# A change to a kernel

A Trainium2 kernel in Tile for eight cores. Each change is traced through the code before it is run; then its result is given, and at the end why.

## The inputs

From the reference program:

~~~python
D_MODEL = 1024
BATCH = 1
SEQ = 512
DEPTH = 1
GRID_W = 64
CTX_LEN = 256
NA_HEAD_DIM = 64
N_NA_HEADS = (D_MODEL // 2) // NA_HEAD_DIM
NA_WIDTH = N_NA_HEADS * NA_HEAD_DIM
NA_WIN_H = 8
NA_WIN_W = 16
NA_QBLOCK_W = 16
NA_KSPAN_W = NA_QBLOCK_W + NA_WIN_W
ROPE_BASE = 10000.0
HG_DK = 128
HG_DV = 128
N_HG_HEADS = (D_MODEL // 2) // HG_DV
HG_KEY_WIDTH = N_HG_HEADS * HG_DK
HG_WIDTH = N_HG_HEADS * HG_DV
HG_CHUNK = 32
MIX_WIDTH = NA_WIDTH + HG_WIDTH
IN_COLS = 3 * NA_WIDTH + 3 * HG_KEY_WIDTH + 2 * HG_WIDTH
N_EXPERTS = 16
EC_CAPACITY_FACTOR = 2
D_EXPERT = ((8 * D_MODEL // 3 + 63) // 64) * 64
RMS_EPS = 1e-6
kernel_name = 'hybrid_na_hgrn2_ec_diffusion_block'
_drawn_inputs = setup_float32
def setup_float32(seed: int = 0) -> dict:
    key = jax.random.key(0)
    ks = jax.random.split(key, 19)
    nrm = jax.random.normal
    d = D_MODEL
    f32 = jnp.float32
    return {
        'x': nrm(ks[0], (BATCH, SEQ, d), f32),
        'c': nrm(ks[1], (BATCH, d), f32),
        'ctx': nrm(ks[2], (BATCH, CTX_LEN, d), f32),
        'c_ctx': nrm(ks[3], (d,), f32),
        'w_mod': 0.5 * d ** -0.5 * nrm(ks[4], (DEPTH, d, 6 * d), f32),
        'b_mod': 0.01 * nrm(ks[5], (DEPTH, 6 * d), f32),
        'g_pre1': 1.0 + 0.05 * nrm(ks[6], (DEPTH, d), f32),
        'g_post1': 1.0 + 0.05 * nrm(ks[7], (DEPTH, d), f32),
        'g_pre2': 1.0 + 0.05 * nrm(ks[8], (DEPTH, d), f32),
        'g_post2': 1.0 + 0.05 * nrm(ks[9], (DEPTH, d), f32),
        'w_in': d ** -0.5 * nrm(ks[10], (DEPTH, d, IN_COLS), f32),
        'w_out': MIX_WIDTH ** -0.5 * nrm(ks[11], (DEPTH, MIX_WIDTH, d), f32),
        'na_rpb': 0.1 * nrm(ks[12], (DEPTH, N_NA_HEADS, 2 * NA_WIN_H - 1, 2 * NA_WIN_W - 1), f32),
        'hg_lb_logits': 0.5 * nrm(ks[13], (DEPTH + 1, HG_KEY_WIDTH), f32),
        'hg_norm': 1.0 + 0.05 * nrm(ks[14], (DEPTH, HG_DV), f32),
        'w_router': d ** -0.5 * nrm(ks[15], (DEPTH, d, N_EXPERTS), f32),
        'w_gate': d ** -0.5 * nrm(ks[16], (DEPTH, N_EXPERTS, d, D_EXPERT), f32),
        'w_up': d ** -0.5 * nrm(ks[17], (DEPTH, N_EXPERTS, d, D_EXPERT), f32),
        'w_down': D_EXPERT ** -0.5 * nrm(ks[18], (DEPTH, N_EXPERTS, D_EXPERT, d), f32),
    }
def setup_float32(seed=0):
    import zlib
    import numpy as np
    out = dict(_drawn_inputs(seed))
    spreads = {}
    factors = {'g_post2': 3.807, 'na_rpb': 3.149}
    for name, (base, spread) in spreads.items():
        noise = np.random.default_rng([zlib.crc32(name.encode()), seed]).standard_normal(out[name].shape)
        drawn = base * np.exp(spread * noise) if base else spread * noise
        out[name] = jnp.asarray(drawn.astype(out[name].dtype))
    for name, factor in factors.items():
        out[name] = (out[name] * factor).astype(out[name].dtype)
    return out
def setup_inputs():
    return {k: jnp.asarray(v).astype(jnp.bfloat16) for k, v in setup_float32(0).items()}
~~~

## The kernel

This version passes the check below. Parts that the changes do not touch are left out, as marked.

~~~python
from contextlib import ExitStack
import numpy as np
from concourse import mybir, bass
F32 = mybir.dt.float32
BF = mybir.dt.bfloat16
F16 = mybir.dt.float16
F32R = mybir.dt.float32r
U8 = mybir.dt.uint8
ACT = mybir.ActivationFunctionType
OP = mybir.AluOpType
AX = mybir.AxisListType
ALL8 = [list(range(8))]
CORES = ("core_a", "core_b", "hbm")
SZ = {F32: 4, BF: 2, F16: 2}
EPS = 1e-6
DEXP = 2752
def input_shard_spec():
    return {
        "w_gate": (None, CORES, None, None),
        "w_up": (None, CORES, None, None),
        "w_down": (None, CORES, None, None),
        "na_rpb": (None, CORES, None, None),
    }
def _tables():
# ... lines 25 to 46 left out
    A = np.concatenate([np.ascontiguousarray(h).view(np.float32), cs.reshape(128, 144),
                        np.tile(np.arange(64, dtype=np.float32), (128, 1))], 1)
    sel = np.zeros((8, 48, 258), np.float16)
# ... lines 50 to 56 left out
    def __init__(self, base, size):
        self.base, self.end, self.cur = base, base + size, base
    def take(self, n):
        n = (n + 31) // 32 * 32
        o = self.cur
        self.cur += n
        assert self.cur <= self.end, f"region over by {self.cur - self.end}"
        return o
def kernel(tc, ins, outs):
    nc = tc.nc
    T = {k: nc.inline_tensor(v, name="tbl_" + k) for k, v in _tables().items()}
    with tc.sbuf_pool(name="main", bufs=1) as M, \
         tc.psum_pool(name="pa", bufs=4) as PA, tc.psum_pool(name="pb", bufs=2) as PB:
        with tc.manual_schedule():
            _body(tc, nc, ins, outs, T, M, PA, PB)
def _body(tc, nc, ins, outs, T, M, PA, PB):
    sy, sc, ve, gp, pe = nc.sync, nc.scalar, nc.vector, nc.gpsimd, nc.tensor
    KB = 1024
    RP = Region(0, 29 * KB)
    LT = Region(29 * KB, 25 * KB)
# ... lines 77 to 81 left out
    def sb(reg, shape, dt, name, off=None):
        n = int(np.prod(shape[1:])) * SZ[dt]
        cnt[0] += 1
        return M.tile(shape, dt, name=f"{name}_{cnt[0]}", offset=reg.take(n) if off is None else off)
    def psa(dt=F32):
        return PA.tile([128, 2048 // SZ[dt]], dt, name="psa", tag="a")
    def psb():
        return PB.tile([128, 1024], F32, name="psb", tag="b")
    stack = ExitStack()
    def open_block(aps, n, stream):
        cc = stack.enter_context(tc.collective(replica_groups=ALL8, shared_outs=aps, sems=n, stream=stream))
        left = list(cc.sems)
        def send(out, in_, pat, kind, sizes=None):
            recv = left.pop(0)
            inc = cc.remote_dma_broadcast_einops(out, in_, remote_sem=recv, sizes=sizes, **{kind: pat})
            cc.wait_inc(recv, inc, acquire=[out])
        return send
# ... lines 99 to 102 left out
    AF = sb(RP, [48, 4, 8, 16], BF, "AF")
    CO = [sb(RP, [128, 4, 64], BF, f"CO{e}") for e in range(2)]
    Hoff = LT.take(8 * KB)
    H = sb(None, [128, 4, 1024], BF, "H", off=Hoff)
    exchange = open_block([m1[:], m2[:], sgr[64:128], ct[:], AF[:], H[:], CO[0][:], CO[1][:]], 9, None)
    pid = nc.partition_id()
    sc.preload_act_table(ACT.Sigmoid)
    ccT = sb(RP, [128, 2, 8], BF, "ccT")
    sc.dma_start(out=ccT[:, 0, :], in_=ins["c"][0].rearrange("(p k) -> p k", k=8))
    sc.dma_start(out=ccT[:, 1, :], in_=ins["c_ctx"].rearrange("(p k) -> p k", k=8))
    wm1 = sb(E1, [128, 8, 256], BF, "wm1")
    xt = sb(E1, [128, 6, 1024], BF, "xt")
# ... lines 115 to 118 left out
    def load(out, in_, eng=sy):
        d = eng.dma_start(out=out, in_=in_)
        if len(early) >= 4:
            tc.add_manual_dep(d.ins, early[-4].ins.name,
                              mybir.DependencyInfo(mybir.DependencyClass.Sync, mybir.DependencyReason.DATA), reason="throttle")
        early.append(d)
        return d
# ... lines 126 to 128 left out
    sc.dma_start(out=tA[:], in_=T["A"][:])
    vecs = [(vst[i * 8:i * 8 + 8, :], ins[n][0].rearrange("(k p) -> k p", p=128)) for i, n in enumerate(("g_pre1", "g_post1", "g_pre2", "g_post2"))]
    vecs += [(vst[32:80, :], ins["b_mod"][0].rearrange("(k p) -> k p", p=128)),
             (vst[80:82, :], ins["hg_lb_logits"][:, bass.ds((pid // 2) * 128, 128)]),
             (vst[82:83, 64:128], ins["hg_norm"][:, bass.ds((pid % 2) * 64, 64)])]
    for i in range(6):
        load(xt[:, i], xv[:, i] if i < 4 else cv[:, i - 4])
        if i == 1:
            load(wm1[:], wmod[:, :, bass.ds(pid * 256, 256)])
        if i >= 2:
            for o_, i_ in vecs[(i - 2) * 2:(i - 1) * 2]:
                sy.dma_start(out=o_, in_=i_)
    tAh = tA[:, 0:288].bitcast(F16)
    id16, rot = tAh[:, 0:128], tAh[:, 128:256]
    cmask = tAh[:, 256:512].rearrange("p (t n) -> p t n", t=2)
    namask = tAh[:, 512:576]
    rope = tA[:, 288:432].rearrange("p (t n) -> p t n", t=2)
    iota = tA[:, 432:496]
    win = ins["w_in"][0].rearrange("(k p) f -> p k f", p=128)
    def wslice(name, pieces):
        w = sb(E1, [128, 8, sum(n for _, n in pieces)], BF, name)
        o = 0
        for col, n in pieces:
            load(w[:, :, o:o + n], win[:, :, bass.ds(col, n)])
            o += n
        return w
    hh = pid // 2
    wzf = wslice("wzf", [(hh * 128 + 2048, 128)])
    wzb = wslice("wzb", [(hh * 128 + 2560, 128)])
    L = 640
    rz = nc.dram_tensor("rpb_skew", [64, L], BF)
    rzoff = E2.cur
    rzs = sb(E2, [64, L], BF, "rzs")
    gp.memset(rzs[:], 0.0)
    load(rzs[:, 80:80 + 465], ins["na_rpb"][0].rearrange("o a b -> o (a b)").broadcast_to([64, 465]))
    wqh = wslice("wqh", [(hh * 128 + 1536, 128)])
    wqk = wslice("wqk", [(pid * 64, 64), (pid * 64 + 512, 64)])
    load(rz[:], rzs[:])
    wvi = wslice("wvi", [(pid * 64 + 1024, 64), (pid * 64 + 3072, 64)])
    wg = wslice("wg", [(pid * 64 + 3584, 64)])
    wm2 = sb(E1, [128, 8, 512], BF, "wm2")
    load(wm2[:], wmod[:, :, bass.ds(pid * 512 + 2048, 512)])
    TTb = sb(E2, [128, 480], BF, "TTb")
    for a in range(2):
        load(TTb[a * 64:a * 64 + 64, 0:467], bass.AP(rz, 80 + (1 - a) * 31 + 15, [[L - 1, 64], [1, 467]]))
    xo = sb(LT, [128, 512], BF, "xo")
    for h in range(2):
        load(xo[h * 64:h * 64 + 64], ins["x"][0][bass.ds(pid * 64, 64), h * 512:(h + 1) * 512])
    sel = sb(RP, [48, 258], F16, "sel")
    load(sel[:], T["sel"][bass.ds(pid, 1)].rearrange("o p n -> (o p) n"))
    wrb = sb(RP, [128, 8, 16], BF, "wrb")
    load(wrb[:], ins["w_router"][0].rearrange("(k p) e -> p k e", p=128))
    tB = sb(RP, [128, 256], F32, "tB")
    id32, pair = tB[:, 0:128], tB[:, 128:256]
    woff = RP.cur
    wo = sb(RP, [128, 8, 1024], BF, "wo")
    slots = [W1.take(8 * KB) for _ in range(2)]
    slots += [B1 + i * 8 * KB for i in (0, 1, 2, 3, 7, 8, 9, 12, 10, 11, 13, 6, 14, 4, 5)]
    wtiles, prev, si, upos = {}, [], [0], [0]
    DEPTH = 4
    def stream(out, in_):
        d = sy.dma_start(out=out, in_=in_)
        if len(prev) >= DEPTH:
            tc.add_manual_dep(d.ins, prev[-DEPTH].ins.name,
                              mybir.DependencyInfo(mybir.DependencyClass.Sync, mybir.DependencyReason.DATA), reason="throttle")
        prev.append(d)
    def wtile(shape, name):
        o = slots[si[0] % len(slots)]
        si[0] += 1
        return sb(None, shape, BF, name, off=o)
    half = [(0, 8), (8, 16), (16, 24)]
    DCH = [[(h * 512, 512, k) for h in range(2) for k in half],
           [(0, 512, k) for k in half] + [(512, 512, (16, 24)), (512, 256, (0, 16)), (768, 256, (0, 16))]]
    units = []
# ... lines 203 to 206 left out
    def load_unit():
        e, kind, c = units[upos[0]]
        upos[0] += 1
        if kind in "gu":
            n = 512 if c < 4 else 352
            src = ins["w_gate" if kind == "g" else "w_up"][0, e].rearrange("(k p) f -> p k f", p=128)
            col = c * 512 if c < 5 else 2048 + 352
            t = wtile([128, 8, n], f"w{kind}{e}{c}")
            st = 2 if c < 4 else 4
            for k in range(0, 8, st):
                stream(t[:, k:k + st, :], src[:, k:k + st, col:col + n])
        else:
            src = ins["w_down"][0, e]
            c0, n, (k0, k1) = DCH[e][c]
            kk = k1 - k0
            t = wtile([128, kk, n], f"wd{e}{c}")
            cuts = [0, 2, 4, 6, 8] if n == 512 and k0 < 16 else [0, 4, 8] if k0 == 16 else [0, 4, 8, 12, 16] if c == 4 else [0, 4, 8, 12, 14, 16]
            for a, b_ in zip(cuts, cuts[1:]):
                p = 128 if k0 < 16 else 88
                r = (k0 + a) * 128 if k0 < 16 else 2048 + a * 88
                stream(t[0:p, a:b_, :], src[r:r + (b_ - a) * p, c0:c0 + n].rearrange("(n p) d -> p n d", p=p))
        wtiles[(e, kind, c)] = t
    def load_upto(n):
        while upos[0] < min(n, len(units)):
            load_unit()
    load_upto(1)
    for h in range(2):
        load(wo[h * 64:(h + 1) * 64], ins["w_out"][0][h * 512:(h + 1) * 512].rearrange("(r p) d -> p r d", p=64))
    load_upto(2)
    ve.tensor_copy(id32, id16)
    ve.tensor_copy(pair, id16)
    ve.tensor_tensor(out=pair[0:64, 64:128], in0=id16[0:64, 64:128], in1=id16[0:64, 0:64], op=OP.add)
    ve.tensor_tensor(out=pair[64:128, 0:64], in0=id16[64:128, 0:64], in1=id16[64:128, 64:128], op=OP.add)
# ... lines 240 to 249 left out
    KG = [sb(RP, [128, 4, 4, 4], F32, f"KG{d}") for d in range(2)]
# ... lines 251 to 255 left out
    for d in range(2):
        gp.memset(KG[d][:], 1.0)
        gp.memset(kp[d][:], 0.0)
    def warm(ap, n):
        for _ in range(n):
            pe.matmul(ap, lhsT=id16, rhs=tAh[:, 256:256 + ap.shape[-1]], start=True, stop=True)
    sil = sb(RP, [128, 2, 8], F32, "sil")
    sc.activation(sil[:], ccT[:], ACT.Sigmoid)
    ve.tensor_tensor(out=sil[:], in0=sil[:], in1=ccT[:], op=OP.mult)
    shl = sb(RP, [128, 8, 4], F16, "shl")
    shv = shl[:].rearrange("p k (v h) -> p v k h", h=2)
    ve.tensor_copy(shv[:, :, :, 0], sil[:])
    ve.tensor_tensor(out=shv[:, :, :, 1], in0=sil[:], in1=shv[:, :, :, 0], op=OP.subtract)
    pm = psa()
    for t in range(2):
        for k in range(8):
            pe.matmul(pm[:, t * 4:t * 4 + 4], lhsT=wm1[:, k, t * 128:(t + 1) * 128], rhs=shl[:, k, :], start=k == 0, stop=k == 7)
    m1s = sb(RP, [128, 4], F32, "m1s")
    ve.tensor_reduce(out=m1s[:], in_=pm[:, 0:8].rearrange("p (a h) -> p a h", h=2), op=OP.add, axis=AX.X)
    exchange(m1[:], m1s[:], "R p f -> S p R f", "repeat")
    zps = [psb(), psb()]
    warm(zps[0][:, 768:1024], 24)
    ss = sb(RP, [128, 6], F32, "ss")
    rs = sb(RP, [128, 6], F32, "rs")
    assert E1.cur <= B1 + 36 * KB
    xh = sb(None, [128, 6, 1024], F16, "xh", off=B1 + 36 * KB)
    def stat_act(i):
        sc.activation(xh[:, i], xt[:, i], ACT.Square, accum_out=ss[:, i:i + 1])
    def stat_dve(i):
        ve.scalar_tensor_tensor(out=xh[:, i], in0=xt[:, i], scalar=1.0, in1=xt[:, i], op0=OP.mult, op1=OP.mult, accum_out=ss[:, i:i + 1])
    def rstd(a, b):
        ve.tensor_scalar(out=rs[:, a:b], in0=ss[:, a:b], scalar1=1.0 / 1024, scalar2=EPS, op0=OP.mult, op1=OP.add)
        gp.tensor_tensor(out=rs[:, a:b], in0=rs[:, a:b], in1=mhalf[:, a:b], op=OP.pow)
    def xscale(i):
        ve.tensor_scalar(out=xh[:, i], in0=xt[:, i], scalar1=rs[:, i:i + 1], scalar2=None, op0=OP.mult)
    for i in (0, 2, 4):
        stat_act(i)
        stat_dve(i + 1)
    idb = sb(RP, [128, 128], BF, "idb")
    ve.tensor_copy(idb[:], id16)
    rstd(0, 6)
    pv = psa(BF)
    pe.transpose(pv[:, 0:96], vst[:], idb[0:96, 0:96])
    warm(zps[0][:, 768:1024], 14)
    vec = sb(RP, [128, 96], F32, "vec")
    ve.tensor_copy(vec[:], pv[:, 0:96])
    lbv = sb(RP, [128, 3], F32, "lbv")
    ve.tensor_scalar(out=lbv[:, 0:1], in0=vec[:, 80:81], scalar1=vec[:, 81:82], scalar2=None, op0=OP.subtract)
    sc.activation(lbv[:, 0:1], lbv[:, 0:1], ACT.Sigmoid)
    ve.tensor_scalar(out=lbv[:, 1:2], in0=lbv[:, 0:1], scalar1=-1.0, scalar2=1.0, op0=OP.mult, op1=OP.add)
    ve.tensor_scalar(out=lbv[:, 2:3], in0=lbv[:, 0:1], scalar1=1.0, scalar2=-1.0, op0=OP.mult, op1=OP.add)
    m1j = m1[:].rearrange("p r (t v) -> p (r t) v", v=2)
    AB = sb(RP, [128, 2, 2, 8], F32, "AB")
    for v in range(2):
        ve.scalar_tensor_tensor(out=AB[:, 0, v, :], in0=m1j[:, 8:16, v], scalar=1.0, in1=vec[:, 40:48], op0=OP.add, op1=OP.add)
        ve.tensor_tensor(out=AB[:, 0, v, :], in0=AB[:, 0, v, :], in1=vec[:, 0:8], op=OP.mult)
        ve.tensor_tensor(out=AB[:, 1, v, :], in0=m1j[:, 0:8, v], in1=vec[:, 32:40], op=OP.add)
    csn = sb(E2, [128, 2, 512], F32, "csn")
    for t in range(2):
        for p0 in range(0, 128, 64):
            gp.tensor_copy(csn[p0:p0 + 32, t].rearrange("p (r c) -> p r c", r=8),
                           rope[p0:p0 + 32, t, 0:8].unsqueeze(2).broadcast_to([32, 8, 64]))
            gp.tensor_copy(csn[p0 + 32:p0 + 64, t].rearrange("p (r c) -> p r c", r=8),
                           rope[p0 + 32:p0 + 64, t, 8:72].unsqueeze(1).broadcast_to([32, 8, 64]))
    for i in range(4):
        xscale(i)
    for i in range(4, 6):
        sc.activation(xh[:, i], xt[:, i], ACT.Copy, scale=rs[:, i:i + 1])
    hT = sb(None, [128, 8, 768], F16, "hT", off=B1 + 4 * KB)
    wz = [wzf, wzb]
    def trans(k):
        pt = psa(F16)
        for i in range(6):
            pe.transpose(pt[:, i * 128:(i + 1) * 128], xh[:, i, k * 128:(k + 1) * 128], id16)
        if k % 2 == 0:
            ve.tensor_scalar(out=hT[:, k, 0:512], in0=pt[:, 0:512], scalar1=AB[:, 0, 0, k:k + 1], scalar2=AB[:, 1, 0, k:k + 1],
                             op0=OP.mult, op1=OP.add)
            ve.tensor_scalar(out=hT[:, k, 512:768], in0=pt[:, 512:768], scalar1=AB[:, 0, 1, k:k + 1], scalar2=AB[:, 1, 1, k:k + 1],
                             op0=OP.mult, op1=OP.add)
        else:
            sc.activation(hT[:, k, 0:512], pt[:, 0:512], ACT.Identity, scale=AB[:, 0, 0, k:k + 1], bias=AB[:, 1, 0, k:k + 1])
            sc.activation(hT[:, k, 512:768], pt[:, 512:768], ACT.Identity, scale=AB[:, 0, 1, k:k + 1], bias=AB[:, 1, 1, k:k + 1])
    def zmm(d, k):
        for a, b_ in ((0, 512), (512, 768)):
            pe.matmul(zps[d][:, a:b_], lhsT=wz[d][:, k, :], rhs=hT[:, k, a:b_], start=k == 0, stop=k == 7)
# ... lines 341 to 348 left out
    def proj(w, c0, c1, a, b, p0=0):
        p = psa()
        o = p[p0:p0 + c1 - c0, 0:b - a]
        for k in range(8):
            pe.matmul(o, lhsT=w[:, k, c0:c1], rhs=hT[:, k, a:b], start=k == 0, stop=k == 7)
        return o
    TT = sb(E2, [128, 14, 64], F16, "TT")
    tv = TTb[:, 0:467]
    TTv = bass.AP(tv.tensor, tv.offset, [list(tv.ap[0]), [31, 14], [1, 64]])
    gp.tensor_tensor(out=TT[:], in0=TTv, in1=namask.unsqueeze(1).broadcast_to([128, 14, 64]), op=OP.add)
    fk = [sb(E2, [128, 768], F32, f"fk{d}") for d in range(2)]
    boff = E2.cur
    b = [sb(E2, [128, 768], F32, f"b{d}") for d in range(2)]
    sg = sb(E2, [128, 512], F16, "sg")
    sgf = sb(E2, [128, 512], F32, "sgf")
    for d in range(2):
        sc.activation(fk[d][:], zps[d][:, 0:768], ACT.Sigmoid)
    sc.preload_act_table_set("natural_log_exp_and_others")
    for d in range(2):
        sc.activation(b[d][:], fk[d][:], ACT.Ln, scale=lbv[:, 1:2], bias=lbv[:, 0:1])
        gp.tensor_scalar(out=fk[d][:], in0=fk[d][:], scalar1=lbv[:, 2:3], scalar2=lbv[:, 1:2], op0=OP.mult, op1=OP.add)
    kps = proj(wqk, 0, 128, 0, 512)
    qk = sb(E2, [128, 512], F16, "qk")
    ve.tensor_scalar(out=qk[:], in0=kps, scalar1=scl[:], scalar2=None, op0=OP.mult)
    qps = proj(wqh, 0, 128, 0, 512)
# ... lines 374 to 389 left out
    def scans(d):
        rv = (lambda a: a) if d == 0 else (lambda a: a[:, ::-1])
        bl, bc = b[d][:, 0:512], b[d][:, 512:768]
        ve.tensor_tensor_scan(out=rv(bl), data0=rmask[:], data1=rv(bl), initial=0.0, op0=OP.mult, op1=OP.add)
        ve.tensor_tensor_scan(out=rv(bc), data0=one256[:], data1=rv(bc), initial=0.0, op0=OP.mult, op1=OP.add)
        ve.tensor_copy(btot[d][:], bc[:, 255:256] if d == 0 else bc[:, 0:1])
    def exps(d):
        bl, bc = b[d][:, 0:512], b[d][:, 512:768]
        sc.activation(eb[d][:], bl, ACT.Exp)
        sc.activation(enb[:], bl, ACT.Exp, scale=-1.0)
        sc.activation(bc, bc, ACT.Exp, scale=-1.0, bias=btot[d][:])
    def v4(ap):
        return ap.rearrange("p (t c j) -> p t c j", t=4, j=32)
    def decays(d):
# ... lines 404 to 407 left out
        ve.tensor_tensor(out=diag, in0=v4(enb[:]), in1=v4(fk[d][:, 0:512]), op=OP.mult)
# ... lines 409 to 418 left out
        ve.tensor_tensor(out=qd[d][:], in0=qf[:], in1=eb[d][:], op=OP.mult)
# ... lines 420 to 425 left out
        F = KG[d][:, :, :, 0 if d == 0 else 3]
        gp.tensor_tensor(out=v4(qt[d][:]), in0=v4(qd[d][:]), in1=F.unsqueeze(3).broadcast_to([128, 4, 4, 32]), op=OP.mult)
    vi = sb(E2, [128, 6, 128], F16, "vi")
    def viproj(half):
        p = psa()
        for j in range(3):
            i = half * 3 + j
            for k in range(8):
                pe.matmul(p[:, j * 128:(j + 1) * 128], lhsT=hT[:, k, i * 128:(i + 1) * 128], rhs=wvi[:, k, :], start=k == 0, stop=k == 7)
        sc.activation(vi[:, half * 3:half * 3 + 3, :], p[:, 0:384].rearrange("p (j n) -> p j n", j=3), ACT.Copy)
# ... lines 436 to 440 left out
    P = sb(None, [128, 4, 768], F16, "P", off=B1 + 36 * KB)
    PT = sb(None, [128, 6, 512], F16, "PT", off=B1 + 42 * KB)
# ... lines 443 to 446 left out
    def score(j):
        s = sps[j] = psb()
        js = slice(j * 128, (j + 1) * 128)
        v0 = (6 - 2 * j) * 64
        pe.matmul(s[:, 0:512], lhsT=id16, rhs=TTf[:, v0:v0 + 512], start=True, stop=False)
        pe.matmul(s[:, 0:512], lhsT=qr[:, js], rhs=kr[:], start=False, stop=True)
        pe.matmul(s[:, 512:768], lhsT=qk[0:64, js], rhs=kc[0:64], start=True, stop=True)
    def smax(j):
        s = sps[j]
        ve.reduce_max(out=nm[j][:], in_=s[:, 0:768], axis=AX.X, negate=True)
        sc.activation(P[:, j], s[:, 0:768], ACT.Exp, bias=nm[j][:], accum_out=ls[j][:])
    def pnorm(j):
        ve.reciprocal(out=ls[j][:], in_=ls[j][:])
        ve.tensor_scalar(out=P[:, j], in0=P[:, j], scalar1=ls[j][:], scalar2=None, op0=OP.mult)
    def ptrans(j, eng):
        pp = psa(F16)
        for i in range(6):
            pe.transpose(pp[:, i * 128:(i + 1) * 128], P[:, j, i * 128:(i + 1) * 128], id16)
        src = pp[:, 0:768].rearrange("p (i n) -> p i n", i=6)
        js = slice(j * 128, (j + 1) * 128)
        if eng == "v":
            ve.tensor_copy(PT[:, :, js], src)
        else:
            sc.activation(PT[:, :, js], src, ACT.Copy)
    at = [sb(E2, [128, 4, 128], F16, f"at{d}", off=rzoff if d else None) for d in range(2)]
    ket = [sb(E2, [128, 6, 128], F16, f"ket{d}", off=boff + 1536 * d) for d in range(2)]
    S = [sb(None, [128, 4, 64], F32, f"S{d}", off=boff + 3072 + 1024 * d) for d in range(2)]
# ... lines 474 to 476 left out
    def amat(d):
        blk = kp[d][:, :, 0:512].rearrange("p t (c s) -> p t c s", s=128)
        pA = psa()
        for t in range(4):
            for c in range(4):
                q0 = t * 128 + c * 32
                pe.matmul(pA[:, q0:q0 + 32], lhsT=blk[:, t, c, :].bitcast(F32R), rhs=qd[d][:, q0:q0 + 32].bitcast(F32R), start=True, stop=True)
        pAs[d] = pA
    def atmul(d):
        ve.tensor_tensor(out=at[d][:], in0=pAs[d][:, 0:512].rearrange("p (t n) -> p t n", t=4),
                         in1=cmask[:, d].unsqueeze(1).broadcast_to([128, 4, 128]), op=OP.mult)
    def ketrans(d):
        pk = psa(F16)
        for i in range(6):
            pe.transpose(pk[:, i * 128:(i + 1) * 128], ke[d][:, i * 128:(i + 1) * 128], id16)
        sc.activation(ket[d][:], pk[:, 0:768].rearrange("p (i n) -> p i n", i=6), ACT.Copy)
# ... lines 493 to 510 left out
    ve.tensor_tensor(out=t2[:], in0=pr[:, 0:512], in1=csn[:, 1], op=OP.mult)
# ... lines 512 to 516 left out
    ve.tensor_tensor(out=qr[:], in0=t1[0:64], in1=t2[0:64], op=OP.add)
    ve.tensor_tensor(out=kr[:], in0=t1[64:128], in1=t2[64:128], op=OP.add)
    exps(1)
    m2s = sb(RP, [128, 4], F32, "m2s")
    ve.tensor_reduce(out=m2s[:], in_=pm2[:, 0:8].rearrange("p (a h) -> p a h", h=2), op=OP.add, axis=AX.X)
# ... lines 522 to 545 left out
    pnorm(3)
    send = sb(RP, [128, 512], F16, "send")
    pn = psa()
    def pv_mm(j):
        js = slice(j * 128, (j + 1) * 128)
        for i in range(6):
            pe.matmul(pn[0:64, js], lhsT=vi[:, i, 0:64], rhs=PT[:, i, js], start=i == 0, stop=i == 5)
# ... lines 553 to 555 left out
    pv_mm(2)
    po = psa()
    for t in range(4):
        o = po[64:128, t * 128:(t + 1) * 128]
# ... lines 560 to 563 left out
    pv_mm(3)
    sc.activation(send[0:64], pn[0:64, 0:512], ACT.Copy)
    exchange(ct[:], send[:], "R p (S f) -> S p R f", "rearrange")
    sc.activation(sgf[64:128], sgf[64:128], ACT.Ln, bias=1.0)
    sc.activation(sgf[64:128], sgf[64:128], ACT.Exp, scale=-1.0)
    ve.tensor_scalar(out=sg[64:128], in0=sgf[64:128], scalar1=vec[64:128, 82:83], scalar2=None, op0=OP.mult)
    exchange(sgr[64:128], sg[64:128, :], "R p (S f) -> S p R f", "rearrange")
    wr = sb(RP, [128, 8, 16], F32, "wr")
    gp.tensor_copy(wr[:], wrb[:])
    mod2 = sb(RP, [128, 32], F32, "mod2")
    V16 = sb(RP, [128, 4, 8], F16, "V16")
    ve.tensor_tensor(out=mod2[:], in0=m2[:].rearrange("p r t -> p (r t)"), in1=vec[:, 48:80], op=OP.add)
    ve.tensor_tensor(out=V16[:, 0], in0=mod2[:, 0:8], in1=vec[:, 8:16], op=OP.mult)
    ve.scalar_tensor_tensor(out=V16[:, 1], in0=mod2[:, 16:24], scalar=1.0, in1=vec[:, 16:24], op0=OP.add, op1=OP.mult)
    ve.tensor_copy(V16[:, 2], mod2[:, 8:16])
    ve.tensor_tensor(out=V16[:, 3], in0=mod2[:, 24:32], in1=vec[:, 24:32], op=OP.mult)
    Vb = sb(LT, [128, 4, 512], F16, "Vb")
    for v in range(4):
        pb_ = psa()
        for h in range(2):
            for j in range(4):
                pe.matmul(pb_[h * 64:(h + 1) * 64, j * 128:(j + 1) * 128], lhsT=V16[:, v, h * 4 + j:h * 4 + j + 1].broadcast_to([128, 64]),
                          rhs=id16, start=True, stop=True)
        if v % 2:
            ve.tensor_copy(Vb[:, v], pb_[:, 0:512])
        else:
            sc.activation(Vb[:, v], pb_[:, 0:512], ACT.Copy)
    G1b, A2b, B2b, g2t = (Vb[:, v] for v in range(4))
    wps = psb()
    warm(wps[:, 0:256], 4)
    sqoff = LT.take(2 * KB)
    sq = sb(None, [128, 512], BF, "sq", off=sqoff)
    ctf = ct[64:128].rearrange("p r t -> p (r t)")
    ve.tensor_tensor(out=sq[64:128], in0=ctf, in1=ctf, op=OP.mult)
    ph = psa()
    sqv = sq[64:128].rearrange("p (h a t) -> p h a t", h=4, a=2)
    for a in range(2):
        pe.matmul(ph[64:128, 0:256], lhsT=ones16[64:128, 0:64], rhs=sqv[:, :, a, :], start=a == 0, stop=a == 1)
    warm(wps[:, 0:256], 10)
    rh = sb(None, [128, 256], F32, "rh", off=sqoff + KB)
    sc.activation(rh[64:128], ph[64:128, 0:256], ACT.Ln, scale=1.0 / 128, bias=epsb[64:128])
    sc.activation(rh[64:128], rh[64:128], ACT.Exp, scale=-0.5)
    ve.tensor_tensor(out=ct[64:128], in0=ct[64:128], in1=sgr[64:128], op=OP.mult)
    ctv = ct[64:128].rearrange("p (h a) t -> p h a t", a=2)
    ve.tensor_tensor(out=ctv, in0=ctv, in1=rh[64:128].rearrange("p (h t) -> p h t", h=4).unsqueeze(2).broadcast_to([64, 4, 2, 64]), op=OP.mult)
    pmx = psa()
    for h in range(2):
        for r in range(8):
            pe.matmul(pmx[h * 64:(h + 1) * 64, 0:512], lhsT=ct[:, r, :], rhs=wo[:, r, h * 512:(h + 1) * 512], start=r == 0, stop=r == 7)
    def rnorm(src, name, beside):
        j_ = sb(None, [128, 512], BF, name + "j", off=sqoff)
        z_ = sb(RP, [128, 2], F32, name)
        sc.activation(j_[:], src, ACT.Square, accum_out=z_[:, 0:1])
        beside()
        pq = psa()
        pe.matmul(pq[:, 0:1], lhsT=pair, rhs=z_[:, 0:1], start=True, stop=True)
        sc.activation(z_[:, 1:2], pq[:, 0:1], ACT.Ln, scale=1.0 / 1024, bias=epsb[:])
        sc.activation(z_[:, 1:2], z_[:, 1:2], ACT.Exp, scale=-0.5)
        return z_[:, 1:2]
    x1 = sb(LT, [128, 512], F32, "x1")
    scroff = LT.take(8 * KB)
    h2 = sb(None, [128, 512], F32, "h2", off=scroff)
    r1 = rnorm(pmx[:, 0:512], "r1", lambda: ve.tensor_tensor(out=x1[:], in0=pmx[:, 0:512], in1=G1b, op=OP.mult))
    ve.scalar_tensor_tensor(out=x1[:], in0=x1[:], scalar=r1, in1=xo[:], op0=OP.mult, op1=OP.add)
    r2 = rnorm(x1[:], "r2", lambda: ve.tensor_tensor(out=h2[:], in0=x1[:], in1=A2b, op=OP.mult))
    ve.scalar_tensor_tensor(out=h2[:], in0=h2[:], scalar=r2, in1=B2b, op0=OP.mult, op1=OP.add)
    htk = sb(None, [128, 512], BF, "htk", off=scroff + 2 * KB)
    pT = psa()
    for j in range(4):
        pe.transpose(pT[:, j * 128:(j + 1) * 128], h2[:, j * 128:(j + 1) * 128], id32)
    h2T = sb(None, [128, 512], F32, "h2T", off=scroff + 3 * KB)
    ve.tensor_copy(h2T[:], pT[:, 0:512])
    pl = psa()
    for k in range(8):
        h, j = divmod(k, 4)
        pe.matmul(pl[0:64, 0:16], lhsT=h2T[:, j * 128 + h * 64:j * 128 + h * 64 + 64], rhs=wr[:, k, :], start=k == 0, stop=k == 7)
    sc.activation(htk[:], h2[:], ACT.Copy)
    rmx = sb(RP, [64, 1], F32, "rmx")
    rsm = sb(RP, [64, 1], F32, "rsm")
    aff = sb(RP, [64, 16], F32, "aff")
    a3 = sb(RP, [64, 3, 16], BF, "a3")
    ve.reduce_max(out=rmx[:], in_=pl[0:64, 0:16], axis=AX.X, negate=True)
    sc.activation(aff[:], pl[0:64, 0:16], ACT.Exp, bias=rmx[:], accum_out=rsm[:])
    ve.reciprocal(out=rsm[:], in_=rsm[:])
    ve.tensor_scalar(out=aff[:], in0=aff[:], scalar1=rsm[:], scalar2=None, op0=OP.mult)
    ve.tensor_copy(a3[:, 0], aff[:])
    ve.tensor_tensor(out=aff[:], in0=aff[:], in1=a3[:, 0], op=OP.subtract)
    ve.tensor_copy(a3[:, 1], aff[:])
    ve.tensor_tensor(out=a3[:, 2], in0=aff[:], in1=a3[:, 1], op=OP.subtract)
    pt_ = psa(BF)
    pe.transpose(pt_[0:48, 0:64], a3[:].rearrange("t q e -> t (q e)"), idb[0:64, 0:64])
    afT = sb(RP, [48, 64], BF, "afT")
    ve.tensor_copy(afT[:], pt_[0:48, 0:64])
    exchange(AF[:], afT[:], "R p (g q) -> S p g R q", "repeat", sizes={"g": 4})
    for h in range(2):
        exchange(H[:, :, h * 512:(h + 1) * 512], htk[h * 64:(h + 1) * 64], "R (g p) f -> S (R p) g f", "repeat", sizes={"g": 4})
    AFf = AF[:].rearrange("e g r p -> e (g r p)")
    AFg = AF[:].rearrange("e g r p -> e g (r p)")
    prow = [psa(), psa()]
    for j in range(2):
        pe.matmul(prow[j][:, 0:512], lhsT=sel[:, j * 128:(j + 1) * 128], rhs=AFf, start=True, stop=True)
    pc = psa()
    for g in range(4):
        pe.matmul(pc[:, g * 2:g * 2 + 2], lhsT=AFg[:, g], rhs=sel[:, 256:258], start=True, stop=True)
    ac = sb(RP, [128, 4, 2], F32, "ac")
    ve.tensor_copy(ac[:], pc[:, 0:8].rearrange("p (g j) -> p g j", j=2))
    nac = sb(RP, [128, 4], F32, "nac")
    ve.tensor_scalar(out=nac[:], in0=ac[:, :, 1], scalar1=-1.0, scalar2=None, op0=OP.mult)
    rank = sb(RP, [128, 4, 2], F32, "rank")
    rk = [sb(RP, [128, 4], F32, f"rk{j}") for j in range(2)]
    junk = sb(None, [128, 512], BF, "junk", off=sqoff)
    junk2 = sb(None, [128, 512], BF, "junk2", off=sqoff + KB)
    for g in range(4):
        ve.tensor_scalar(out=junk[:], in0=prow[0][:, 0:512], scalar1=ac[:, g, 0:1], scalar2=0.0, op0=OP.is_gt, op1=OP.add,
                         accum_out=rk[0][:, g:g + 1])
        sc.activation(junk2[:], prow[1][:, 0:512], ACT.Sign, bias=nac[:, g:g + 1], accum_out=rk[1][:, g:g + 1])
    ve.tensor_copy(rank[:, :, 0], rk[0][:])
    ve.tensor_scalar(out=rank[:, :, 1], in0=rk[1][:], scalar1=0.5, scalar2=255.5, op0=OP.mult, op1=OP.add)
    OH = sb(None, [128, 8, 64], BF, "OH", off=scroff + 5 * KB)
    OG = sb(None, [128, 8, 64], BF, "OG", off=scroff + 6 * KB)
    ve.tensor_tensor(out=OH[:], in0=iota.unsqueeze(1).broadcast_to([128, 8, 64]),
                     in1=rank[:].rearrange("p g j -> p (g j)").unsqueeze(2).broadcast_to([128, 8, 64]), op=OP.is_equal)
    px_ = [psa(), psa()]
    warm(px_[0][:, 0:256], 24)
    for k in range(8):
        for g in range(4):
            pe.matmul(px_[k // 4][:, (k % 4) * 128:(k % 4 + 1) * 128], lhsT=H[:, g, k * 128:(k + 1) * 128],
                      rhs=OH[:, 2 * g:2 * g + 2, :], start=g == 0, stop=g == 3)
    sc.preload_act_table(ACT.Silu)
    xs = sb(None, [128, 8, 128], BF, "xs", off=woff)
    ve.tensor_copy(xs[:, 0:4], px_[0][:, 0:512].rearrange("p (k s) -> p k s", k=4))
    sc.activation(xs[:, 4:8], px_[1][:, 0:512].rearrange("p (k s) -> p k s", k=4), ACT.Copy)
    ve.tensor_tensor(out=OG[:], in0=OH[:], in1=ac[:].rearrange("p g j -> p (g j)").unsqueeze(2).broadcast_to([128, 8, 64]), op=OP.mult)
    pg = psa(BF)
    for g in range(4):
        pe.transpose(pg[:, g * 128:(g + 1) * 128], OG[:, 2 * g:2 * g + 2, :], idb[:])
    oht = sb(None, [128, 8, 4, 16], BF, "oht", off=woff + 14 * KB)
    ve.tensor_copy(oht[:].rearrange("s r g p -> s g r p"), pg[:, 0:512].rearrange("s (g r p) -> s g r p", g=4, r=8))
    for e in range(2):
        exchange(CO[e][:], oht[e * 64:(e + 1) * 64].rearrange("s r g p -> s (r g p)"), "R (g p) (S f) -> S (R p) g f", "rearrange", sizes={"g": 4})
    stack.close()
    Y = [sb(None, [128, 4, 1024], BF, "Y0", off=Hoff)]
    Y += [sb(None, [128, 4, n], BF, f"Y1{o}", off=scroff + o * KB) for o, n in ((0, 512), (4, 256), (6, 256))]
    exchange = open_block([y[:] for y in Y], 4, "y")
    load_upto(17)
    yp = psb()
    pz, pzb = psa(), psa()
    y16 = [sb(None, [64, 1024], BF, f"y{e}", off=woff + (2 + 2 * e) * KB) for e in range(2)]
    zs = sb(RP, [128, 4], F32, "zs")
    zj = sb(None, [128, 512], F32, "zj", off=sqoff)
    pzg = sb(None, [128, 512], F32, "pzg", off=slots[0])
    def gateup(e, c, hid):
        xe = xs[:, :, e * 64:(e + 1) * 64]
        wgt, wut = wtiles[(e, "g", c)], wtiles[(e, "u", c)]
        m = 128 if c < 4 else 88
        p = psa()
        for q, w in ((0, wgt), (1, wut)):
            for i in range(4):
                for k in range(8):
                    pe.matmul(p[0:m, q * 256 + i * 64:q * 256 + i * 64 + 64], lhsT=w[:, k, i * m:(i + 1) * m], rhs=xe[:, k, :],
                              start=k == 0, stop=k == 7)
        gs = M.tile([128, 256], F32, name=f"gs{e}{c}", offset=woff + (6 + c % 2) * KB)
        sc.activation(gs[0:m], p[0:m, 0:256], ACT.Silu)
        ve.tensor_tensor(out=hid[0:m, c * 4:c * 4 + 4, :], in0=gs[0:m].rearrange("p (i t) -> p i t", t=64),
                         in1=p[0:m, 256:512].rearrange("p (i t) -> p i t", t=64), op=OP.mult)
    def down(e, c, hid, first, last):
        c0, n, (k0, k1) = DCH[e][c]
        wd = wtiles[(e, "d", c)]
        m = 128 if k0 < 16 else 88
        for k in range(k0, k1):
            pieces = [(c0, n)] if n == 256 or e == 0 or c < 3 else [(c0, 256), (c0 + 256, 256)]
            for a, w in pieces:
                o = 0 if a == 768 else a
                pe.matmul(yp[e * 64:(e + 1) * 64, o:o + w], lhsT=hid[0:m, k, :], rhs=wd[0:m, k - k0, a - c0:a - c0 + w],
                          start=k == first, stop=k == last)
    def combine(h, a, w, Yt, ya, e, start, stop):
        for g in range(4):
            pe.matmul((pzb if (h, a) == (1, 256) else pz)[h * 64:(h + 1) * 64, a:a + w], lhsT=CO[e][:, g, :], rhs=Yt[:, g, ya:ya + w],
                      start=start and g == 0, stop=stop and g == 3)
    def partial(lo, hi, a, w, col):
        src = pz if col == 0 else pzb
        sc.activation(zj[lo:hi, a:a + w], src[lo:hi, a:a + w], ACT.Square, accum_out=zs[lo:hi, col:col + 1])
        ve.tensor_tensor(out=pzg[lo:hi, a:a + w], in0=src[lo:hi, a:a + w], in1=g2t[lo:hi, a:a + w], op=OP.mult)
    for e in range(2):
        hid = sb(None, [128, 24, 64], BF, f"hid{e}", off=woff + (8 + 3 * e) * KB)
        for c in range(6):
            gateup(e, c, hid)
            load_upto(17 + e * 18 + 2 * c + 2)
        if e == 0:
            for c in range(6):
                down(e, c, hid, 0, 23)
                load_upto(17 + 12 + c + 1)
            ve.tensor_copy(y16[0][:], yp[0:64, :])
            exchange(Y[0][:], y16[0][:], "R (g p) f -> S (R p) g f", "repeat", sizes={"g": 4})
        else:
            sc.preload_act_table(ACT.Sqrt)
            combine(0, 0, 512, Y[0], 0, 0, True, False)
            combine(1, 0, 256, Y[0], 512, 0, True, False)
            combine(1, 256, 256, Y[0], 768, 0, True, False)
            for c in range(6):
                down(e, c, hid, 0 if c < 3 else 16, 23 if c < 3 else 15)
                if c == 2:
                    ve.tensor_copy(y16[1][:, 0:512], yp[64:128, 0:512])
                    exchange(Y[1][:], y16[1][:, 0:512], "R (g p) f -> S (R p) g f", "repeat", sizes={"g": 4})
                if c == 3:
                    combine(0, 0, 512, Y[1], 0, 1, False, True)
                if c >= 4:
                    o = 512 + (c - 4) * 256
                    yo = 512 if c == 4 else 0
                    ve.tensor_copy(y16[1][:, o:o + 256], yp[64:128, yo:yo + 256])
                    exchange(Y[c - 2][:], y16[1][:, o:o + 256], "R (g p) f -> S (R p) g f", "repeat", sizes={"g": 4})
    stack.close()
    ob = [sb(None, [128, 4, 256], BF, f"ob{q}", off=Hoff + q * 2 * KB) for q in range(4)]
    exchange = open_block([o[:] for o in ob], 4, "o")
    partial(0, 64, 0, 512, 0)
    combine(1, 0, 256, Y[2], 0, 1, False, True)
    partial(64, 128, 0, 256, 0)
    warm(yp[:, 0:256], 10)
    combine(1, 256, 256, Y[3], 0, 1, False, True)
    ve.memset(zs[0:64, 1:2], 0.0)
    partial(64, 128, 256, 256, 1)
    pq = psa()
    for a in range(2):
        pe.matmul(pq[:, 0:1], lhsT=pair, rhs=zs[:, a:a + 1], start=a == 0, stop=a == 1)
    sc.activation(zs[:, 2:3], pq[:, 0:1], ACT.Sqrt, scale=1.0 / 1024, bias=epsb[:])
    ve.reciprocal(out=zs[:, 2:3], in_=zs[:, 2:3])
    x2 = sb(None, [128, 2, 256], BF, "x2", off=woff)
    ov = outs[0][0].rearrange("(P g) (h q d) -> q P h g d", g=4, h=2, q=2)
    for q in range(2):
        qs = slice(q * 256, (q + 1) * 256)
        ve.scalar_tensor_tensor(out=x2[:, q], in0=pzg[:, qs], scalar=zs[:, 2:3], in1=x1[:, qs], op0=OP.mult, op1=OP.add)
        for h in range(2):
            exchange(ob[q * 2 + h][:], x2[h * 64:(h + 1) * 64, q], "R (p g) f -> S (R p) g f", "repeat", sizes={"g": 4})
    for q in range(2):
        for h in range(2):
            eng = sy if h == 0 else sc
            eng.dma_start(out=ov[q, :, h], in_=ob[q * 2 + h][:])
    stack.close()
    print("usage", [(n, (r.cur - r.base) / 1024, (r.end - r.base) / 1024) for n, r in (("RP", RP), ("LT", LT), ("E1", E1), ("E2", E2))])
~~~

## The check

Each version is built for the chip and then run in the instruction-level simulator with its race detector on. The run must end, and the outputs must be finite and agree with the reference within bounds. A version can fail by a data race, a semaphore race, a deadlock, NaN or inf, wrong values, a read of memory that it has not written, or a refusal by the build. The simulator fills memory that was never written with NaN and refuses most reads of bytes that still belong to an earlier tile. Tile gives a tile its slot at its first write; tiles of one tag take their slots in the order in which the code first writes them, while other ready work may be reordered; a deadlock over slots is found when the kernel is built.

## Change 1, to the kernel above

~~~diff
--- before.py
+++ after.py
@@ -184,6 +184,7 @@
     wo = sb(RP, [128, 8, 1024], BF, "wo")
     slots = [W1.take(8 * KB) for _ in range(2)]
     slots += [B1 + i * 8 * KB for i in (0, 1, 2, 3, 7, 8, 9, 12, 10, 11, 13, 6, 14, 4, 5)]
+    extra = []
     wtiles, prev, si, upos = {}, [], [0], [0]
     DEPTH = 4
     def stream(out, in_):
@@ -193,7 +194,8 @@
                               mybir.DependencyInfo(mybir.DependencyClass.Sync, mybir.DependencyReason.DATA), reason="throttle")
         prev.append(d)
     def wtile(shape, name):
-        o = slots[si[0] % len(slots)]
+        i, n = si[0], len(slots)
+        o = slots[i] if i < n else extra[i - n] if i < n + 2 else slots[(i - n - 2) % n]
         si[0] += 1
         return sb(None, shape, BF, name, off=o)
     half = [(0, 8), (8, 16), (16, 24)]
@@ -577,6 +579,7 @@
     ve.scalar_tensor_tensor(out=V16[:, 1], in0=mod2[:, 16:24], scalar=1.0, in1=vec[:, 16:24], op0=OP.add, op1=OP.mult)
     ve.tensor_copy(V16[:, 2], mod2[:, 8:16])
     ve.tensor_tensor(out=V16[:, 3], in0=mod2[:, 24:32], in1=vec[:, 24:32], op=OP.mult)
+    vboff = LT.cur
     Vb = sb(LT, [128, 4, 512], F16, "Vb")
     for v in range(4):
         pb_ = psa()
@@ -679,8 +682,8 @@
         sc.activation(junk2[:], prow[1][:, 0:512], ACT.Sign, bias=nac[:, g:g + 1], accum_out=rk[1][:, g:g + 1])
     ve.tensor_copy(rank[:, :, 0], rk[0][:])
     ve.tensor_scalar(out=rank[:, :, 1], in0=rk[1][:], scalar1=0.5, scalar2=255.5, op0=OP.mult, op1=OP.add)
-    OH = sb(None, [128, 8, 64], BF, "OH", off=scroff + 5 * KB)
-    OG = sb(None, [128, 8, 64], BF, "OG", off=scroff + 6 * KB)
+    OH = sb(None, [128, 8, 64], BF, "OH", off=vboff + KB)
+    OG = sb(None, [128, 8, 64], BF, "OG", off=vboff + 2 * KB)
     ve.tensor_tensor(out=OH[:], in0=iota.unsqueeze(1).broadcast_to([128, 8, 64]),
                      in1=rank[:].rearrange("p g j -> p (g j)").unsqueeze(2).broadcast_to([128, 8, 64]), op=OP.is_equal)
     px_ = [psa(), psa()]
@@ -697,18 +700,17 @@
     pg = psa(BF)
     for g in range(4):
         pe.transpose(pg[:, g * 128:(g + 1) * 128], OG[:, 2 * g:2 * g + 2, :], idb[:])
-    oht = sb(None, [128, 8, 4, 16], BF, "oht", off=woff + 14 * KB)
+    oht = sb(None, [128, 8, 4, 16], BF, "oht", off=woff + 7 * KB)
     ve.tensor_copy(oht[:].rearrange("s r g p -> s g r p"), pg[:, 0:512].rearrange("s (g r p) -> s g r p", g=4, r=8))
     for e in range(2):
         exchange(CO[e][:], oht[e * 64:(e + 1) * 64].rearrange("s r g p -> s (r g p)"), "R (g p) (S f) -> S (R p) g f", "rearrange", sizes={"g": 4})
     stack.close()
     Y = [sb(None, [128, 4, 1024], BF, "Y0", off=Hoff)]
-    Y += [sb(None, [128, 4, n], BF, f"Y1{o}", off=scroff + o * KB) for o, n in ((0, 512), (4, 256), (6, 256))]
-    exchange = open_block([y[:] for y in Y], 4, "y")
-    load_upto(17)
+    exchange = open_block([Y[0][:]], 1, "y")
+    extra += [woff + 8 * KB, scroff]
+    load_upto(19)
     yp = psb()
-    pz, pzb = psa(), psa()
-    y16 = [sb(None, [64, 1024], BF, f"y{e}", off=woff + (2 + 2 * e) * KB) for e in range(2)]
+    y16 = [sb(None, [64, 1024], BF, f"y{e}", off=woff + (8 + 2 * e) * KB) for e in range(2)]
     zs = sb(RP, [128, 4], F32, "zs")
     zj = sb(None, [128, 512], F32, "zj", off=sqoff)
     pzg = sb(None, [128, 512], F32, "pzg", off=slots[0])
@@ -722,7 +724,7 @@
                 for k in range(8):
                     pe.matmul(p[0:m, q * 256 + i * 64:q * 256 + i * 64 + 64], lhsT=w[:, k, i * m:(i + 1) * m], rhs=xe[:, k, :],
                               start=k == 0, stop=k == 7)
-        gs = M.tile([128, 256], F32, name=f"gs{e}{c}", offset=woff + (6 + c % 2) * KB)
+        gs = M.tile([128, 256], F32, name=f"gs{e}{c}", offset=woff + (2 + c % 2) * KB)
         sc.activation(gs[0:m], p[0:m, 0:256], ACT.Silu)
         ve.tensor_tensor(out=hid[0:m, c * 4:c * 4 + 4, :], in0=gs[0:m].rearrange("p (i t) -> p i t", t=64),
                          in1=p[0:m, 256:512].rearrange("p (i t) -> p i t", t=64), op=OP.mult)
@@ -738,25 +740,30 @@
                           start=k == first, stop=k == last)
     def combine(h, a, w, Yt, ya, e, start, stop):
         for g in range(4):
-            pe.matmul((pzb if (h, a) == (1, 256) else pz)[h * 64:(h + 1) * 64, a:a + w], lhsT=CO[e][:, g, :], rhs=Yt[:, g, ya:ya + w],
+            pe.matmul((pz if h == 0 else pzb if a else pza)[h * 64:(h + 1) * 64, a:a + w], lhsT=CO[e][:, g, :], rhs=Yt[:, g, ya:ya + w],
                       start=start and g == 0, stop=stop and g == 3)
     def partial(lo, hi, a, w, col):
-        src = pz if col == 0 else pzb
+        src = pz if lo == 0 else pzb if a else pza
         sc.activation(zj[lo:hi, a:a + w], src[lo:hi, a:a + w], ACT.Square, accum_out=zs[lo:hi, col:col + 1])
         ve.tensor_tensor(out=pzg[lo:hi, a:a + w], in0=src[lo:hi, a:a + w], in1=g2t[lo:hi, a:a + w], op=OP.mult)
     for e in range(2):
-        hid = sb(None, [128, 24, 64], BF, f"hid{e}", off=woff + (8 + 3 * e) * KB)
+        hid = sb(None, [128, 24, 64], BF, f"hid{e}", off=woff + (4, 12)[e] * KB)
         for c in range(6):
             gateup(e, c, hid)
-            load_upto(17 + e * 18 + 2 * c + 2)
+            load_upto(19 + e * 18 + 2 * c + 2)
+            if (e, c) == (1, 0):
+                stack.close()
+                Y += [sb(None, [128, 4, n], BF, f"Y1{o}", off=scroff + o * KB) for o, n in ((0, 512), (4, 256), (6, 256))]
+                exchange = open_block([y[:] for y in Y[1:]], 3, "y1")
         if e == 0:
             for c in range(6):
                 down(e, c, hid, 0, 23)
-                load_upto(17 + 12 + c + 1)
+                load_upto(19 + 12 + c + 1)
             ve.tensor_copy(y16[0][:], yp[0:64, :])
             exchange(Y[0][:], y16[0][:], "R (g p) f -> S (R p) g f", "repeat", sizes={"g": 4})
         else:
             sc.preload_act_table(ACT.Sqrt)
+            pz, pza, pzb = psa(), psa(), psa()
             combine(0, 0, 512, Y[0], 0, 0, True, False)
             combine(1, 0, 256, Y[0], 512, 0, True, False)
             combine(1, 256, 256, Y[0], 768, 0, True, False)
@@ -775,14 +782,15 @@
     stack.close()
     ob = [sb(None, [128, 4, 256], BF, f"ob{q}", off=Hoff + q * 2 * KB) for q in range(4)]
     exchange = open_block([o[:] for o in ob], 4, "o")
+    pq = psa()
     partial(0, 64, 0, 512, 0)
+    ve.memset(zs[0:64, 1:2], 0.0)
+    warm(pq[:, 0:256], 8)
     combine(1, 0, 256, Y[2], 0, 1, False, True)
     partial(64, 128, 0, 256, 0)
-    warm(yp[:, 0:256], 10)
+    warm(pq[:, 0:256], 15)
     combine(1, 256, 256, Y[3], 0, 1, False, True)
-    ve.memset(zs[0:64, 1:2], 0.0)
     partial(64, 128, 256, 256, 1)
-    pq = psa()
     for a in range(2):
         pe.matmul(pq[:, 0:1], lhsT=pair, rhs=zs[:, a:a + 1], start=a == 0, stop=a == 1)
     sc.activation(zs[:, 2:3], pq[:, 0:1], ACT.Sqrt, scale=1.0 / 1024, bias=epsb[:])
~~~

### Trace

1. Hunks in order.
 - `extra = []`: an empty list of extra slot offsets.
 - `wtile`: index-to-offset map; units 17 and 18 go to `extra`.
 - `vboff = LT.cur`: records the base of `Vb`.
 - `OH`, `OG`: moved from `scroff` +5/+6 KB to `vboff` +1/+2 KB.
 - `oht`: moved from `woff` +14 to +7 KB. Block "y" shrinks to `Y[0]` with 1 semaphore; `extra += [woff + 8 * KB, scroff]`; `load_upto(19)`; `pz`/`pzb` no longer made here; `y16` at `woff` +8/+10 KB.
 - `gs`: `woff` +2/+3 KB.
 - `combine`/`partial`: three accumulators `pz`, `pza`, `pzb`, tag "a".
 - `hid`: `woff` +4 and +12 KB; load counts rise by 2; after `gateup(1, 0)` the block closes and "y1" opens with 3 semaphores.
 - `pz, pza, pzb = psa(), psa(), psa()` before the first `combine`.
 - Tail: `pq` made early, `memset` of `zs` moved up, warm matmuls go to `pq`.

2. The slot map. `len(slots)` is 2 + 15 = 17. Units 0 to 16 use `slots[0..16]`; i = 17 gives `extra[0]`, 18 gives `extra[1]`, 19 gives `slots[0]`, 35 gives `slots[16]`. Is `extra` indexed while empty? Printed calls before it is filled ask for 1 and 2 units; the old code asked for 17 in total just here. Any left-out call below 18 is safe, and `extra +=` precedes `load_upto(19)`.

3. Is each reused slot consumed before its next load is issued? The list of units is left out; the old constants (18 per expert, 2 per `gateup`, 1 per `down`) fit g/u pairs 0 to 11 and downs 12 to 17 for expert 0. After `gateup(0,0)`, `load_upto(21)` loads units 19 and 20 into slots 0 and 1, held by units 0 and 1, just consumed. After `gateup(0,5)`, 31: unit 30 takes slot 11, held by unit 11. After `down(0,0)`, 32: unit 31 takes slot 12. After `down(0,4)`, 36: unit 35 takes slot 16, held by down 4. Later calls hit `min(n, len(units))`. No load waits for a consumer behind it.

4. `extra[0]`, `woff` +8..16 KB. Under it lay `wo`, last read by the `pmx` matmuls. Unit 17 is the last expert-0 down tile: `DCH[0][5]` is `(512, 512, (16, 24))`, shape [128,8,512] BF, 8,192 bytes. It writes partitions 0:88, and `down` reads `wd[0:m]` with m = 88, so no unwritten byte is read.

5. The rest of `woff`: `xs` 8·128·2 = 2,048 bytes at 0..2; `gs` 1 KB each at 2 and 3; `hid0` 24·64·2 = 3,072 bytes at 4..7; `oht` 8·4·16·2 = 1,024 bytes at 7..8. These are disjoint. `y16[0]` at 8..10 is written after all of `down(0, ·)`, the last reader of unit 17; `y16[1]` at 10..12 and `hid1` at 12..15 come later still. `x2` covers 0..1 after `xs` is finished. `hid` rows: chunk 5 writes indices 20..23 on 88 partitions, and `down` reads those with m = 88.

6. `extra[1]`, `scroff`, 8 KB. Earlier tiles there are `h2` 0..2, `htk` 2..3, `h2T` 3..5, last read by the transposes and the copy into `htk`, the `H` exchanges and `pl`. `OH` and `OG` have left. Unit 18 is the first expert-1 gate or up tile, [128,8,512] BF. Both tiles of that pair are read in `gateup(1, 0)`. The `Y1` tiles over `scroff` open just after it, so their remote writers must find unit 18 finished; `shared_outs` carries that readiness, as it did for `OH`/`OG` before. The first send into them is at `c == 2` of the downs.

7. `OH` at `vboff` +1 KB and `OG` at +2 KB. `Vb` is [128,4,512] F16, 4,096 bytes: `G1b` 0..1, `A2b` 1..2, `B2b` 2..3, `g2t` 3..4. `A2b` is last read by the `h2` product, `B2b` by the `scalar_tensor_tensor` into `h2`; both feed the router, hence `rank`, hence `OH`. So the bytes are dead when `OH` is first written, and `g2t` in 3..4 is not touched.

8. Does tile ownership make this a cycle? `partial` still reads `g2t` of the same `Vb` tile much later. Were `OH`'s first write to wait for the whole of `Vb`, it would wait for `partial`, which depends on `OH`. These tiles carry explicit `offset=` under `manual_schedule`, and the printed lines do not show whether overlap is settled by tile or by byte. By bytes, no accessor conflicts: every read of 1..3 KB of `Vb` precedes the write of `OH`, and every later read is in 3..4 KB. This remains the open risk.

9. Blocks and semaphores. The first block uses 9 sends (`m1`, `m2`, `ct`, `sgr`, `AF`, two `H`, two `CO`). "y" has 1 semaphore, popped by the `Y[0]` send after the expert-0 downs; the close is after `gateup(1, 0)`, so nothing is left unused. "y1" has 3, popped at c = 2, 4 and 5; `Y[c - 2]` gives `Y[2]` and `Y[3]`, list length 4. `combine` reads `Y[0]` after its block closes, ordered by `acquire=[out]`. `Y[0]` is at `Hoff`, away from all `y1` outputs; `ob` reuses `Hoff` only in "o".

10. PSUM tag "a", four banks. During the gateups only `p` tiles live in it. Then `pz`, `pza`, `pzb` take three in write order, and `pq`, first written by `warm(pq[:, 0:256], 8)`, takes the fourth. No other "a" tile follows, so there is no slot cycle. The closures find `pz`, `pza`, `pzb` bound before the first `combine`, and `partial` runs later.

11. Accumulation. The Trainium skill's PSUM page has `first_mm` clear a bank's bits on the quadrants written. `pz` holds rows 0..63, columns 0..511; `pza` rows 64..127, columns 0..255; `pzb` rows 64..127, columns 256..511: one group per bank. Expert-0 `combine` starts, expert-1 continues with `start=False`, and nothing else writes those banks between. While `partial(0, 64, ...)` reads `pz`, the warm matmuls write `pq` and `combine` writes `pza`; the banks are separate. ACT and DVE both read `pz`, a same-bank pair that Tile serializes.

12. Tail values. `partial` writes `zs` column 0 on both halves and column 1 on 64:128; the `memset` fills column 1 of 0:64 before the `pair` matmuls. The final `pq[:, 0:1]` group begins with `start=True` and overwrites what `warm` left. `pzg` at `slots[0]` follows unit 19, whose reader is `gateup(1, 0)`. `zj` at `sqoff` covers `junk` and `junk2`, both finished.

13. Weighing. Slots, offsets, semaphore counts and banks all balance. The riskiest new access is `OH` over the middle of `Vb` while `g2t` stays live; the line closing it in bytes is `G1b, A2b, B2b, g2t = (Vb[:, v] for v in range(4))`, which puts `g2t` beyond `OG`. Should ownership be held per whole tile, a deadlock at the build is the alternative. The forecast is a pass, with that reservation.

Verdict before the run: it passes the check (chance of passing: 69 in 100).

### Result

The version deadlocked.

~~~text
concourse.bass_interp.DeadlockException: Deadlock detected!
Tile OH_126_1028 (needed by I-1030, InstTensorTensor from kernel.py::687) is waiting for a slot of tag 'offset=39936 bytes=1024 bufs=1 align_bytes=32' of pool 'main' (bufs=1); live tiles on the bytes of that tag's free slots: Vb_103_857.
Tile wu10_154_1257 (needed by I-1258, InstDMACopy from kernel.py::191) is waiting for a slot of tag 'offset=55296 bytes=8192 bufs=1 align_bytes=32' of pool 'main' (bufs=1); all of that tag's slots are held by wg00_28_179.
If the tiles on a line above must be live at the same time, raise bufs= for their tag or give some of them another tag.
If tiles on the same bytes must be live at the same time, give one of them other bytes, for example with offset= or a larger ring window.
Core 0, ins I-1057, InstMatmult from kernel.py::693 deadlocked waiting for instruction I-1030, InstTensorTensor from kernel.py::687 to complete in instruction I-1057
Core 0, ins I-1058, InstMatmult from kernel.py::693 deadlocked waiting for instruction I-1030, InstTensorTensor from kernel.py::687 to complete in instruction I-1058
Core 0, ins I-1058, InstMatmult from kernel.py::693 deadlocked waiting for instruction I-1057, InstMatmult from kernel.py::693 to start in instruction I-1058
Core 0, ins I-1059, InstMatmult from kernel.py::693 deadlocked waiting for instruction I-1058, InstMatmult from kernel.py::693 to start in instruction I-1059
Core 0, ins I-1062, InstMatmult from kernel.py::693 deadlocked waiting for instruction I
~~~

## Trying a fix

Step 8 found this as its open risk: ownership goes by tile. `OH_126_1028` (offset 39936, 1024 bytes) waits for `Vb_103_857`, kept live by `g2t`. `wu10` waiting on `wg00` only follows. The four vectors need separate tiles, so `OH` and `OG` cover finished ones.

~~~diff
--- before.py
+++ after.py
@@ -581,5 +581,5 @@
     ve.tensor_tensor(out=V16[:, 3], in0=mod2[:, 24:32], in1=vec[:, 24:32], op=OP.mult)
     vboff = LT.cur
-    Vb = sb(LT, [128, 4, 512], F16, "Vb")
+    Vb = [sb(LT, [128, 512], F16, f"Vb{v}") for v in range(4)]
     for v in range(4):
         pb_ = psa()
@@ -589,8 +589,8 @@
                           rhs=id16, start=True, stop=True)
         if v % 2:
-            ve.tensor_copy(Vb[:, v], pb_[:, 0:512])
+            ve.tensor_copy(Vb[v][:], pb_[:, 0:512])
         else:
-            sc.activation(Vb[:, v], pb_[:, 0:512], ACT.Copy)
-    G1b, A2b, B2b, g2t = (Vb[:, v] for v in range(4))
+            sc.activation(Vb[v][:], pb_[:, 0:512], ACT.Copy)
+    G1b, A2b, B2b, g2t = (Vb[v][:] for v in range(4))
     wps = psb()
     warm(wps[:, 0:256], 4)
~~~

Each vector takes 1,024 bytes, so the `LT` total and all offsets stay as they were. `OH` lies exactly on `A2b` and `OG` on `B2b`, both last read before the router, while `g2t` owns only 3..4 KB. That removes the cycle and lets `gateup(0, 0)` release `wg00`. What the deadlock may have hidden is the later part: `wg10` over `htk`, the extra block "y1" and the four tag "a" banks. These balance in the printed code, so a pass is likely. Chance of passing: 84 in 100.

The patched version was refused by the build.

~~~text
[INTERNAL_ERROR] [NCC_INLA001] Unhandled exception with message: === BIR verification failed ===
Reason: Instruction output is consumed by FP32r matmult I-657 but is not rounded to FP32r
Instruction: I-630
Opcode: TensorTensor
Instruction Source: (TensorTensor: I-630)Source Kernel "test_kernel:timed_kernel"File "kernel.py",line 421
~~~

### A second try, on top of the first

The run shows the first fault gone: no deadlock is reported, and one it hid now shows. Line 421 of the patched file is, counting the two lines added above it, `ve.tensor_tensor(out=qd[d][:], in0=qf[:], in1=eb[d][:], op=OP.mult)`. I-630 there writes plain F32. `amat` alone among printed matmuls reads `qd` through `bitcast(F32R)`, so I-657 is likely one of its matmuls, and the verifier wants a rounded producer. Neither place is altered by change 1 or the first patch; the printed lines do not show why the starting version was accepted. Here the writer of `qd` and its reader in `amat` must agree on the format. Rounding `qd` alone leaves `kp`, whose writers lie partly in left-out lines; reading both operands of `amat` as F32 covers every writer.

~~~diff
--- before.py
+++ after.py
@@ -483,5 +483,5 @@
             for c in range(4):
                 q0 = t * 128 + c * 32
-                pe.matmul(pA[:, q0:q0 + 32], lhsT=blk[:, t, c, :].bitcast(F32R), rhs=qd[d][:, q0:q0 + 32].bitcast(F32R), start=True, stop=True)
+                pe.matmul(pA[:, q0:q0 + 32], lhsT=blk[:, t, c, :], rhs=qd[d][:, q0:q0 + 32], start=True, stop=True)
         pAs[d] = pA
     def atmul(d):
~~~

With both operands F32, no printed matmul is FP32r, so the rule on rounded producers has nothing left to refuse here. The kernel already runs F32 matmuls in `pl` and the `pair` sums, and the products only gain precision; bytes, banks and slots stay as they were. The cost is more work for TensorE in `amat`. What remains open is an FP32r matmul in a left-out line, or a later refusal or race that this message hid. Chance of passing: 77 in 100.

The patched version passed the check.

The run confirms that no slot cycle is left and that the verifier accepts plain F32 operands in `amat`; the patched version was not run on a chip. Both faults are cured, and `amat` gives up its FP32r reads. Only the matmul line in `amat` differs and the refusal is gone, so `I-657` was one of its matmuls. That `kp` needed the same care is a guess at left-out lines; no run tested rounding at the write of `qd`. Neither "more work for TensorE" nor "only gain precision" was measured.

## Why change 1 failed

Tile frees a tile as a whole, once all its accessors are done. Before the change, `OH` and `OG` lay at `scroff`, away from `Vb`. After it, the first write of `OH` waits for the last use of `Vb`, the read of `g2t` in `partial`, and `partial` needs results that are computed from `OH`.

The second refusal has its own rule, and its message applies it to `I-630`: its output, which an FP32r matmul consumes, is not rounded to FP32r where it is written. The printed lines do not show why the starting version met it.

On a chip. The build stops while the instructions are being ordered, so no program exists and nothing reaches a chip.

The trace in hindsight. Step 8 asked the right question: "Were `OH`'s first write to wait for the whole of `Vb`, it would wait for `partial`". It then closed by bytes, "no accessor conflicts", and treated ownership as unknown. With a tile freed as a whole, once all its accessors are done, `g2t` as the view `Vb[:, v]` of one tile, read in `partial`, is enough to show the cycle.

Step 7's "So the bytes are dead when `OH` is first written" is true of readers of those bytes but not of the tile, and step 13's "Slots, offsets, semaphore counts and banks all balance" is false of the offsets for the same reason. The alternative that step 13 named, a deadlock at the build, is what came.

The slot map in step 2 holds: unit 19 returns to `slots[0]`. Step 3's "No load waits for a consumer behind it" also holds; the load of unit 19 was stuck only because `gateup(0, 0)`, the reader of `wg00`, was stuck behind `OH`. The patched version keeps the new slots, offsets and blocks, and passes with them. The FP32r refusal concerns a write of `qd` that the change does not touch, so the trace had no hunk that led to it.

To carry over. When a change lays a new tile by `offset=` on part of a larger tile, find the last use of the whole larger tile, through every view of it, and check that this use does not wait, by data or by queue order, for anything that needs the new tile.
